# A change to a kernel

A Trainium2 kernel in raw Bass. Each change is traced through the code before it is run; then its result is given, and at the end why.

## The inputs

From the reference program:

~~~python
D_MODEL = 2048
BATCH = 1
SEQ = 512
DEPTH = 2
N_EVEN = (DEPTH + 1) // 2
N_ODD = DEPTH // 2
RWKV_WIDTH = D_MODEL // 2
RWKV_HEAD = 64
RWKV_HEADS = RWKV_WIDTH // RWKV_HEAD
RWKV_LORA = 64
S5_WIDTH = D_MODEL // 2
S5_GROUP = 16
S5_GROUPS = S5_WIDTH // S5_GROUP
S5_STATE = 64
A_IN = 4 * RWKV_WIDTH + 2 * RWKV_LORA
B_IN = 2 * S5_WIDTH
EVEN_IN = A_IN + B_IN
EVEN_MIX = RWKV_WIDTH + S5_WIDTH
MLA_HEADS = 16
QK_NOPE = 128
QK_ROPE = 64
V_HEAD = 128
Q_LORA = 512
KV_LORA = 512
MLA_WIDTH = MLA_HEADS * V_HEAD
ODD_IN = Q_LORA + KV_LORA + QK_ROPE + MLA_WIDTH
ROPE_BASE = 10000.0
Q_BLOCK = 128
NORM_EPS = 1e-6
LNX_EPS = 64e-5
kernel_name = 'hybrid_rwkv7_s5_mla_trunk'
~~~

The reference program's inputs, by name, type and shape:

~~~text
x: float32 [1, 512, 2048]
c: float32 [1, 2048]
positions: int32 [1, 512]
ev_ada_w: float32 [1, 2048, 6144]
ev_ada_b: float32 [1, 6144]
ev_norm_pre: float32 [1, 2048]
ev_norm_post: float32 [1, 2048]
ev_w_in: float32 [1, 2048, 6272]
ev_mu: float32 [1, 4224]
ev_w0: float32 [1, 1024]
ev_w2: float32 [1, 64, 1024]
ev_a0: float32 [1, 1024]
ev_a2: float32 [1, 64, 1024]
ev_k_k: float32 [1, 1024]
ev_k_a: float32 [1, 1024]
ev_r_k: float32 [1, 1024]
ev_lnx_g: float32 [1, 1024]
ev_lnx_b: float32 [1, 1024]
ev_lam_re: float32 [1, 64, 64]
ev_lam_im: float32 [1, 64, 64]
ev_log_dt: float32 [1, 64]
ev_b_re: float32 [1, 64, 64, 16]
ev_b_im: float32 [1, 64, 64, 16]
ev_c_re: float32 [1, 64, 16, 64]
ev_c_im: float32 [1, 64, 16, 64]
ev_d: float32 [1, 1024]
ev_glu_w: float32 [1, 1024, 1024]
ev_glu_b: float32 [1, 1024]
ev_w_out: float32 [1, 2048, 2048]
od_ada_w: float32 [1, 2048, 6144]
od_ada_b: float32 [1, 6144]
od_norm_pre: float32 [1, 2048]
od_norm_post: float32 [1, 2048]
od_w_in: float32 [1, 2048, 3136]
od_q_norm: float32 [1, 512]
od_w_q_up: float32 [1, 512, 3072]
od_kv_norm: float32 [1, 512]
od_w_kv_up: float32 [1, 512, 4096]
od_w_out: float32 [1, 2048, 2048]
~~~

## The kernel

This version passes the check below. Parts that the changes do not touch are left out, as marked.

~~~python
import concourse.bass as bass
from concourse import mybir
from contextlib import ExitStack
import numpy as np
F32 = mybir.dt.float32
F32R = mybir.dt.float32r
ALU = mybir.AluOpType
ACT = mybir.ActivationFunctionType
AX = mybir.AxisListType
P = 128
D = 2048
L = 512
# ... lines 13 to 17 left out
CH = 64
NC = L // CH
LEVELS = 6
# ... lines 21 to 51 left out
class Chain:
    def __init__(self, eng, sem):
        self.eng, self.sem, self.base, self.n = eng, sem, 0, 0
# ... lines 55 to 59 left out
    def wait(self):
        self.eng.wait_ge(self.sem, self.base + self.n)
    def enter(self, i, per, first=0):
        self.saved, self.per = self.base + self.n, per
        self.base, self.n = i * per + (self.saved - first * per), 0
# ... lines 65 to 67 left out
class Banks:
    def __init__(self, banks):
        self.banks, self.jobs = banks, []
    def add(self, key, reader):
        self.jobs.append((key, reader))
    def number(self, key):
        return [k for k, _ in self.jobs].index(key) + 1
    def engine(self, key):
        return dict(self.jobs)[key]
    def copies(self, key):
        who = self.engine(key)
        return [k for k, r in self.jobs if r == who].index(key) + 1
    def total(self, who):
        return sum(r == who for _, r in self.jobs)
    def bank(self, key):
        return self.banks[(self.number(key) - 1) % len(self.banks)]
    def before(self, key):
        n = self.number(key) - 1 - len(self.banks)
        return self.jobs[n][0] if n >= 0 else None
def rwkv_jobs():
    jobs = Banks(range(6))
    for u in range(2):
        jobs.add(("decay", u), "act")
        jobs.add(("rate", u), "act")
    for u in range(2):
        jobs.add(("norm", u), "dve")
    for u in range(2):
        jobs.add(("bonus", u), "dve")
        for x in "bk":
            for c in range(0, NC, 2):
                jobs.add(("pairs", x, u, c), "dve")
        for x in "bkv":
            for c in range(0, NC, 4):
                jobs.add(("turn", x, u, c), "act")
    for n in range(LEVELS):
        for u in range(2):
            for c in range(0, NC, 4):
                jobs.add(("at", n, u, c), "dve")
        for u in range(2 if n else 0):
            for c in range(0, NC, 4):
                if n < LEVELS - 1:
                    jobs.add(("inv", n, u, c), "dve")
                jobs.add(("invT", n, u, c), "dve")
    for c in range(NC):
        for x, who in (("w", "act"), ("u", "act"), ("s", "dve")):
            for u in range(2):
                jobs.add((x, c, u), who)
    for x in ("mean", "var"):
        for u in range(2):
            jobs.add((x, u), "dve" if x == "mean" else "act")
    return jobs
# ... lines 119 to 122 left out
def s5_count(turn, key, among=tuple(S5_JOBS)):
# ... lines 124 to 140 left out
def attention_jobs():
    jobs = Banks(range(6))
    for a in range(2):
        jobs.add(("qn", a), "act")
        jobs.add(("qp", a), "dve")
        jobs.add(("key", a), "act")
    for a in range(2):
        for b in range(TT):
            jobs.add(("s", a, b), "act")
    for n in range(2):
        jobs.add(("v", n), "act")
    for a in range(2):
        for b in range(TT):
            jobs.add(("pt", a, b), "dve")
    assert len(jobs.jobs) % 6 == 0
    return jobs
def trunk(nc, A, out):
    ctx = ExitStack()
    with ctx:
# ... lines 160 to 171 left out
        def sem(name):
            return ctx.enter_context(nc.semaphore(name))
# ... lines 174 to 185 left out
        ident = sb("ident", [P, P])
# ... lines 187 to 219 left out
        tri = sb("tri", [P, 3 * CH])
        corner = sb("corner", [P, LEVELS + 1, P])
        two = lambda name, shape: [sb(f"{name}{u}", shape) for u in range(2)]
# ... lines 223 to 228 left out
        grow = two("grow", [P, NC, CH + 1])
        bonus = two("bonus", [P, L])
        ra = two("ra", [P, NC, 3 * CH])
        wu = two("wu", [P, 2, P])
        state = two("state", [P, 2, P])
        b_t, k_t, v_t = two("b_t", [P, NC, P]), two("k_t", [P, NC, P]), two("v_t", [P, NC, P])
# ... lines 235 to 238 left out
        rb, rk = zip(*[[sb(f"{n}{u}", [P, NC, 3 * CH]) for n in ("rb", "rk_")] for u in range(2)])
        b_d, k_d, v_d = two("b_d", [P, NC, P]), two("k_d", [P, NC, P]), two("v_d", [P, NC, P])
        inv, at_inv, inv_t = b_d, k_d, v_d
        rj = rwkv_jobs()
# ... lines 243 to 293 left out
        here = top[0]
        cq = sb("cq", [P, 8, L])
        ktmp = sb("ktmp", [P, L])
        pos = sb("pos", [P, L], mybir.dt.int32)
        r1, r2, rms_kv = sb("r1", [P, L]), sb("r2", [P, L]), sb("rms_kv", [P, L])
        assert top[0] <= keep + 80 * 1024
        top[0] = here
        probs = [sb(f"probs{a}", [P, TT, L]) for a in range(2)]
        qn, qp, key9 = ([sb(f"{n}{a}", [P, L]) for a in range(2)] for n in ("qn", "qp", "key"))
        v9 = sb("v9", [P, TT, 2 * P])
        assert top[0] <= keep + 80 * 1024
        top[0] = keep + 144 * 1024
        pt9 = [sb(f"pt9{n}", [P, L]) for n in range(2)]
        neg_tri = sb("neg_tri", [P, P])
        stat = sum_parts
        aj = attention_jobs()
        mix_tiles = y6[:, :, :].rearrange("p a (b t) -> p (a b) t", t=L)
        ps = [ctx.enter_context(nc.psum_tensor(f"ps{i}", [P, 512], F32)) for i in range(8)]
        def col(name, i, n=1):
            o = COLS[name][0]
            return cols[:, o + i:o + i + n]
        def rcol(name, i, j=0, step=1, rows=slice(0, P)):
            o, n = COLS[name]
            return cols[rows, o:o + n // step * step].rearrange("p (a b) -> p a b", b=step)[:, i, j:j + 1]
        raw_full = [sem(f"raw_full{s}") for s in range(2)]
        hi_ready, lo_ready, piece_used = sem("hi_ready"), sem("lo_ready"), sem("piece_used")
        phase_over = sem("phase_over")
        dve_chain, act_chain = sem("dve_chain"), sem("act_chain")
        cols_in, ident_in, x_in, gb_in, gp1_in = (sem(n) for n in (
            "cols_in", "ident_in", "x_in", "gb_in", "gp1_in"))
        consts_set, csilu_set = sem("consts_set"), sem("csilu_set")
        ada1_full = [sem(f"ada1_full{s}") for s in range(A_SLOTS)]
        ada2_full = [sem(f"ada2_full{s}") for s in range(2)]
        ada1_used, ada2_used = sem("ada1_used"), sem("ada2_used")
        acc_ready, mod_sums, mod_ready = sem("acc_ready"), sem("mod_sums"), sem("mod_ready")
        x_normed, x_turned, z_scaled = sem("x_normed"), sem("x_turned"), sem("z_scaled")
        z_ready, root_done = sem("z_ready"), sem("root_done")
        proj_out = sem("proj_out")
        mixed = sem("mixed")
        res_stored = [sem(f"res_stored{s}") for s in range(2)]
        u_stored = [sem(f"u_stored{s}") for s in range(2)]
# ... lines 335 to 341 stand in the diff
            "norm_root", "bonus_ready", "bonus_in", "operands", "v_blocks", "state_zero"))
        y_out, y_centred, y_squared = sem("y_out"), sem("y_centred"), sem("y_squared")
        y_ready, y_copied, y_normed, y_summed = (sem(n) for n in (
            "y_ready", "y_copied", "y_normed", "y_summed"))
        mix_stored = sem("mix_stored")
        s5_in, d_in, ucm_in, kpad_ready, u_grouped, zeros_set = (sem(n) for n in (
            "s5_in", "d_in", "ucm_in", "kpad_ready", "u_grouped", "zeros_set"))
        s_job, s_act = sem("s_job"), sem("s_act")
        s5_angle, s5_sine, s5_mag = sem("s5_angle"), sem("s5_sine"), sem("s5_mag")
        w_ready, x_ready, w3_in = sem("w_ready"), sem("x_ready"), [sem(f"w3_in{n}") for n in range(2)]
        gy_stored = sem("gy_stored")
        gy_in, sgt_in = ([sem(f"{n}{s}") for s in range(2)] for n in ("gy_in", "sgt_in"))
        gy_split, glu_out, glu_mixed = sem("gy_split"), sem("glu_out"), sem("glu_mixed")
        mix_in, mix_split, out_read, h_in, out_scaled, squares_summed = (sem(n) for n in (
            "mix_in", "mix_split", "out_read", "h_in", "out_scaled", "squares_summed"))
        h_ready, h_stored = sem("h_ready"), sem("h_stored")
        rope_in, angle, rope_sine = sem("rope_in"), sem("angle"), sem("rope_sine")
        in1_read, key_rotated, key_folded = (sem(n) for n in (
            "in1_read", "key_rotated", "key_folded"))
        c_squared, c_summed, c_root, c_hi, c_split = (sem(n) for n in (
            "c_squared", "c_summed", "c_root", "c_hi", "c_split"))
        a_job, a_act, a_dve = sem("a_job"), sem("a_act"), sem("a_dve")
        max_ready, probs_ready, o_ready, o_read = (sem(n) for n in (
            "max_ready", "probs_ready", "o_ready", "o_read"))
        block = ctx.enter_context(nc.Block())
        def load_piece(sp, k, n):
            s = n % 2
            if isinstance(k, int) and k == 0 and n < 2:
                pass
            else:
                sp.wait_ge(hi_ready, k * 2 + (n - 1))
                sp.wait_ge(lo_ready, k * 2 + (n - 1))
            sp.dma_start(raw[s][:, :], A["ws"][k + n // 2, s]).then_inc(raw_full[s], 16)
        def split_hi(act, k, n):
            s = n % 2
            act.wait_ge(raw_full[s], k * 16 + (n // 2 + 1) * 16)
            if not (isinstance(k, int) and k == 0 and n < 2):
                act.wait_ge(piece_used, k * 2 + (n - 1))
            act.activation(whi[s][:, :], raw[s][:, :], ACT.Copy).then_inc(hi_ready, 1)
        def split_lo(pool, k, n):
            s = n % 2
# ... lines 383 to 400 left out
        def _(sp):
            sp.dma_start(cols[:, :], A["cols"]).then_inc(cols_in, 16)
            sp.dma_start(ident[:, :], A["ident"]).then_inc(ident_in, 16)
# ... lines 404 to 456 left out
            for name, buf in (("blk1", blk1), ("starts", starts), ("tri", tri), ("corner", corner)):
# ... lines 458 to 460 left out
            with sp.Fori(0, FT // 2 - 1) as k:
                sp.wait_ge(r_job, k * len(rj.jobs) + rj.number(("rate", 1)))
# ... lines 463 to 465 left out
                sp.wait_ge(r_dve, k * rj.total("dve") + (1 + rj.copies(("bonus", 1))))
# ... lines 467 to 471 left out
            sp.wait_ge(r_dve, (FT // 2 - 1) * rj.total("dve") + 1 + rj.copies(("invT", LEVELS - 1, 1, 4)))
# ... lines 473 to 524 left out
            store_h(h1_d, 0)
            sp.wait_ge(phase_over, 3 * 5)
            sp.dma_start(pos[:, :], A["pos"].partition_broadcast(P)).then_inc(rope_in, 16)
            sp.dma_start(rope_c[:, :], A["rope_c"]).then_inc(rope_in, 16)
            sp.dma_start(fold[:, :], A["fold"]).then_inc(rope_in, 16)
            sp.dma_start(neg_tri[:, :], A["neg_tri"]).then_inc(rope_in, 16)
            load_piece(sp, 0, P_IN1 + 2)
            with sp.Fori(0, 12) as k:
                load_piece(sp, k, P_IN1 + 3)
                load_piece(sp, k, P_IN1 + 4)
            with sp.Fori(0, 8) as k:
                load_piece(sp, k, P_UP + 2)
                load_piece(sp, k, P_UP + 3)
            for first, end in ((0, 2), (2, 7)):
                with sp.Fori(first, end) as k:
                    load_piece(sp, k, P_OUT1 + 2)
                    load_piece(sp, k, P_OUT1 + 3)
                if first == 0:
                    sp.wait_ge(mix_split, 2 * KT)
                    sp.dma_start(x6[:, :, :], h1_d.rearrange("(a p) d -> p a d", p=P)).then_inc(h_in, 16)
            store_h(out[0], 1)
            sp.wait_ge(h_stored, 32 * TT)
        @block.gpsimd
        def _(pool):
            pool.memset(ones[:, :], 1.0).then_inc(consts_set, 1)
            with pool.Fori(0, P_GLU // 2) as k:
                split_lo(pool, k, 0)
                split_lo(pool, k, 1)
            split_lo(pool, P_GLU // 2, 0)
            pool.wait_ge(phase_over, 6)
            for b in (v_d, b_d, k_d):
                for u in range(2):
                    pool.memset(b[u][:, :, :], 0.0).then_inc(blocks_zero, 1)
            pool.sem_inc(y_ready, 2)
            with pool.Fori(0, FT // 2) as k:
                for u in range(2):
                    pool.wait_ge(exp_done, k * 2 + (u + 1))
                    pool.wait_ge(bonus_in, k * 2 + (u + 1))
                    for h in range(2):
                        rows, blk = slice(64 * h, 64 * h + 64), slice(64 * h, 64 * h + 64)
                        pool.tensor_tensor(
# ... lines 566 to 571 stand in the diff
                    pool.tensor_tensor(y_t[u], y_t[u], bonus[u][:, :], ALU.add).then_inc(y_summed, 1)
                    pool.wait_ge(y_summed, k * 2 + (u + 1))
                    pool.wait_ge(sg_in[u], k * 16 + 16)
                    pool.tensor_tensor(sg[u][:, :], y_t[u], sg[u][:, :], ALU.mult).then_inc(y_ready, 1)
            pool.wait_ge(phase_over, 3 * 3)
            for zeros in (kpad[0][:, :, :], kpad[1][:, :, :], xst[:, :, 0:1]):
                pool.memset(zeros, 0.0).then_inc(zeros_set, 1)
            split_lo(pool, P_GLU // 2, 1)
            with pool.Fori(P_GLU // 2 + 1, N_PIECES // 2) as k:
                split_lo(pool, k, 0)
                split_lo(pool, k, 1)
        @block.scalar
        def _(act):
            ch = Chain(act, act_chain)
            act.wait_ge(cols_in, 16)
            act.activation(csilu[:, :], col("c", 0, 16), ACT.Silu).then_inc(csilu_set, 1)
            def norm_stage(layer, xt, ztmp, squares):
                if layer == 0:
                    act.wait_ge(x_in, 16)
                for t in range(TT):
                    if layer == 1:
                        act.wait_ge(h_ready, t + 1)
                    ch(act.activation(squares[t], xt[:, t, :], ACT.Square, accum_out=small[:, t:t + 1]))
                ch.wait()
                act.activation(small[:, 4:8], small[:, 0:4], ACT.Sqrt, bias=EPS,
                               scale=1.0 / D).then_inc(root_done, 1)
                if layer == 0:
                    split_hi(act, 0, 0)
                act.wait_ge(mod_ready, 3 * layer + 1)
                for k in range(KT):
                    act.wait_ge(x_turned, KT * layer + k + 1)
                    if k >= 2:
                        act.wait_ge(z_ready, KT * layer + k - 1)
                    act.activation(ztmp[:, k % 2, :], ps[2 + k % 2][:, :], ACT.Identity,
                                   bias=modc[layer][:, k:k + 1],
                                   scale=modc[layer][:, 16 + k:17 + k]).then_inc(z_scaled, 1)
            norm_stage(0, xt, ztmp, [w[:, :] for w in (*whi, *wlo)])
            over(act, 1)
            split_hi(act, 0, 1)
            act.wait_ge(piece_used, 1)
            act.activation(shift[:, 0, 1:257], ps[7][:, 0:256], ACT.Copy).then_inc(proj_out, 1)
# ... lines 613 to 623 left out
            def store_group(k, u, silu):
                act.wait_ge(mixed, k * 2 + (u + 2))
                if silu:
                    ch(act.activation(res[u][:, :, :], res[u][:, :, :], ACT.Silu))
                    ch.wait()
                act.dma_start(mixed_d[k * 2 + u].rearrange("j p t -> p j t"),
                              res[u][:, :, :]).then_inc(res_stored[u], 16)
            with act.Fori(0, 6) as k:
                ch.enter(k, 2)
# ... lines 633 to 636 left out
            with act.Fori(6, 8) as k:
                ch.enter(k, 4, 6)
# ... lines 639 to 642 left out
            def u_group(k, u, first):
# ... lines 644 to 653 left out
                ch.wait()
# ... lines 655 to 660 left out
            for k in range(10, 12):
                for u in range(2):
# ... lines 663 to 669 left out
                    ch.wait()
# ... lines 671 to 674 left out
            act.wait_ge(blocks_zero, 6)
            act.sem_inc(r_act, 1)
            with act.Fori(0, FT // 2) as k:
                ch.enter(k, 2)
                def job(key):
                    act.wait_ge(r_job, k * len(rj.jobs) + rj.number(key))
                    return ps[rj.bank(key)]
# ... lines 682 to 695 left out
                for u in range(2):
                    act.wait_ge(cum_done, k * 2 + (u + 1))
                    ch(act.activation(grow[u][:, :, 1:], cum[u][:, :].rearrange(
                        "p (c t) -> p c t", c=NC), ACT.Exp, scale=-DECAY))
                    act.activation(shrink[u][:, :], cum[u][:, :], ACT.Exp, scale=DECAY)\
                       .then_inc(exp_done, 1)
                for u in range(2):
                    for h in range(2):
                        act.activation(
                            v_d[u][64 * h:64 * h + 64, :, 64 * h:64 * h + 64],
                            rkv[u][64 * h:64 * h + 64, 2, :].rearrange("p (c t) -> p c t", c=NC),
                            ACT.Copy).then_inc(v_blocks, 1)
                act.wait_ge(y_ready, k * 2 + 2)
                for u in range(2):
                    for x, to in (("b", b_t), ("k", k_t), ("v", v_t)):
                        for c in range(0, NC, 4):
# ... lines 712 to 714 left out
                for u in range(2):
                    act.wait_ge(r_dve, k * rj.total("dve") + (1 + rj.copies(("bonus", u))))
                    act.activation(bonus[u][:, :], bonus[u][:, :], ACT.Identity,
                                   bias=rcol("lnxb", k, u, 2)).then_inc(bonus_ready, 1)
                for c in range(NC):
# ... lines 720 to 793 left out
            def act_turn(turn, b, f, g):
                if not isinstance(turn, int) and turn[1] == 0:
                    ch.enter(turn[0], 2, 1)
# ... lines 797 to 812 left out
            def out_group(layer, k, u, last=False):
# ... lines 814 to 819 left out
                ch.wait()
# ... lines 821 to 825 left out
            def out_stage(layer):
                if layer == 0:
                    act.wait_ge(glu_out, 4)
                    ch.wait()
                act.sem_inc(out_read, 2)
                turns = 3 if layer else 4
                with act.Fori(0, turns) as k:
                    ch.enter(k, 6)
# ... lines 834 to 847 left out
            act.sem_inc(in1_read, 2)
# ... lines 849 to 858 left out
            with act.Fori(0, 2) as k:
                ch.enter(k, 2)
# ... lines 861 to 864 left out
            for first, end in ((0, 2), (2, 4)):
                with act.Fori(first, end) as k:
                    ch.enter(k, 2, first)
# ... lines 868 to 880 left out
            act.sem_inc(a_act, aj.total("act"))
            with act.Fori(0, H // 2) as k:
                def job(key):
                    act.wait_ge(a_job, k * len(aj.jobs) + aj.number(key))
# ... lines 885 to 907 left out
        def _(pe):
# ... lines 909 to 1000 left out
            with pe.Fori(0, FT // 2) as k:
                def has_read(*keys):
                    for who, count in (("dve", r_dve), ("act", r_act)):
                        counts = [1 + rj.copies(x) for x in keys if rj.engine(x) == who]
                        if counts:
                            pe.wait_ge(count, k * rj.total(who) + max(counts))
                def bank(key, *needs):
                    old = rj.before(key)
                    has_read(*needs, *([] if old is None else [old]))
                    return ps[rj.bank(key)]
                def mm(out_ap, a, b, start, stop):
                    return pe.matmul(out_ap, a, b, start=start, stop=stop)
                pe.wait_ge(r_act, k * rj.total("act") + 1)
                pe.wait_ge(r_dve, k * rj.total("dve") + 1)
                for u in range(2):
                    pe.wait_ge(pair_in[u], k * 32 + 32)
                    for n, x in enumerate(("decay", "rate")):
                        b = bank((x, u))
                        mm(b[:, :], lora[u][:, n, :], lo_in[:, :], True, True).then_inc(r_job, 1)
                for u in range(2):
                    b = bank(("norm", u))
                    pe.wait_ge(mask_in, 64)
                    pe.wait_ge(key_squared, k * 2 + (u + 1))
                    mm(b[:, :], blk1[:, :], sq[u][:, :], True, True).then_inc(r_job, 1)
                for u in range(2):
                    b = bank(("bonus", u))
                    pe.wait_ge(bonus_in, k * 2 + (u + 1))
                    mm(b[:, :], blk1[:, :], bonus[u][:, :], True, True).then_inc(r_job, 1)
                    for x, src in (("b", b_d), ("k", k_d)):
                        for c in range(0, NC, 2):
                            b = bank(("pairs", x, u, c))
                            if x == "b":
                                pe.wait_ge(operands, k * 2 + (u + 1))
                            else:
                                pe.wait_ge(keys_decayed, k * 4 + (2 * u + 2))
                            for i in range(2):
                                last = mm(b[:, i * 192:i * 192 + 192], src[u][:, c + i, :],
                                          ra[u][:, c + i, :], True, True)
                            last.then_inc(r_job, 1)
                    for x, src in (("b", b_d), ("k", k_d), ("v", v_d)):
                        for c in range(0, NC, 4):
                            b = bank(("turn", x, u, c))
                            if x == "v":
                                pe.wait_ge(v_blocks, k * 4 + (2 * u + 2))
                            for i in range(4):
                                last = pe.transpose(b[:, i * P:(i + 1) * P],
                                                    src[u][:, c + i, :], ident[:, :])
                            last.then_inc(r_job, 1)
                for n in range(LEVELS):
                    for u in range(2):
                        for c in range(0, NC, 4):
                            b = bank(("at", n, u, c), ("pairs", "b", u, c + 2) if n == 0 else
                                     ("at", 0, u, c) if n == 1 else ("inv", n - 1, u, c))
                            for i in range(4):
                                if n == 0:
                                    last = pe.transpose(b[:, i * P:(i + 1) * P],
                                                        rb[u][:, c + i, CH:], ident[:, :])
                                else:
                                    last = mm(b[:, i * P:(i + 1) * P], rb[u][:, c + i, CH:],
                                              inv[u][:, c + i, :], True, True)
                            last.then_inc(r_job, 1)
# ... lines 1062 to 1067 stand in the diff
                                    t = inv_t[u][:, c + i, :]
                                    y = at_inv[u][:, c + i, :]
                                    last = mm(b[:, i * P:(i + 1) * P], *((t, y) if x == "inv" else (y, t)),
                                              True, True)
                                last.then_inc(r_job, 1)
                for c in range(NC):
                    old, new = c % 2, (c + 1) % 2
                    for u in range(2):
                        b = bank(("w", c, u), *([] if c else [("turn", "v", u, 4),
                                                              ("pairs", "k", u, 6)]))
                        mm(b[:, 0:P], rk[u][:, c, CH:], v_t[u][:, c, :], True, False)
                        if c:
                            has_read(("s", c - 1, u))
                        else:
                            pe.wait_ge(state_zero, k * 2 + 2)
                        mm(b[:, 0:P], ra[u][:, c, CH:], state[u][:, old, :], False, True)\
                            .then_inc(r_job, 1)
                    for u in range(2):
                        b = bank(("u", c, u), ("w", c, u),
                                 *([] if c else [("invT", LEVELS - 1, u, 4)]))
                        mm(b[:, 0:P], inv_t[u][:, c, :], wu[u][:, 0, :], True, True).then_inc(r_job, 1)
                    for u in range(2):
                        b = bank(("s", c, u))
                        mm(b[:, 0:P], ident[:, :], state[u][:, old, :], True, False)
                        mm(b[:, 0:P], k_t[u][:, c, :], v_t[u][:, c, :], False, False)
                        has_read(("u", c, u))
                        mm(b[:, 0:P], b_t[u][:, c, :], wu[u][:, 1, :], False, True)\
                            .then_inc(r_job, 1)
                    for u in range(2):
                        y = ps[6 + u][:, c * CH:(c + 1) * CH]
                        mm(y, state[u][:, old, :], ra[u][:, c, 0:CH], True, False)
                        mm(y, wu[u][:, 1, :], rb[u][:, c, 0:CH], False, False)
                        last = mm(y, v_t[u][:, c, :], rk[u][:, c, 0:CH], False, True)
                        if c == NC - 1:
                            last.then_inc(y_out, 1)
                for u in range(2):
                    b = bank(("mean", u))
                    pe.wait_ge(y_copied, k * 2 + (u + 1))
                    mm(b[:, :], blk1[:, :], y_t[u], True, True).then_inc(r_job, 1)
                for u in range(2):
                    b = bank(("var", u))
                    pe.wait_ge(y_squared, k * 2 + (u + 1))
                    mm(b[:, :], blk1[:, :], sq[u][:, :], True, True).then_inc(r_job, 1)
# ... lines 1111 to 1114 left out
            def turn_tables(turn, k, n):
                p = ps[S5_JOBS["uc"]]
                pe.wait_ge(u_grouped, k * 2 + (n + 1))
                for g in range(GB):
                    last = pe.matmul(p[:, g * C8:(g + 1) * C8], ugm[:, g, :], ident[0:C8, 0:C8],
# ... lines 1120 to 1122 left out
                for m in range(2):
                    p = ps[S5_JOBS[f"wv{m}"]]
                    for g in range(4):
                        last = pe.transpose(p[:, g * P:(g + 1) * P], wvt[:, 4 * m + g, :, :].rearrange(
                            "p j q -> p (j q)"), ident[:, :])
# ... lines 1128 to 1136 left out
            def pe_turn(turn, b, f, g):
# ... lines 1138 to 1169 left out
                for j in range(T8):
                    last = pe.matmul(p[:, j * C8:(j + 1) * C8], ycm[:, j, :], ident[0:C8, 0:C8],
# ... lines 1172 to 1228 left out
            with pe.Fori(0, H // 2) as k:
                def read9(*keys):
                    for who, count in (("dve", a_dve), ("act", a_act)):
                        turn = aj.total(who)
                        counts = [turn + aj.copies(x) for x in keys if aj.engine(x) == who]
                        if counts:
                            pe.wait_ge(count, k * turn + max(counts))
                def bank9(key, *needs):
                    old, counts = aj.before(key), {"dve": [], "act": []}
                    for x in (*needs, *([old] if old else [])):
                        counts[aj.engine(x)].append(aj.total(aj.engine(x)) + aj.copies(x))
                    if old is None:
                        x = aj.jobs[aj.number(key) - 1 - len(aj.banks)][0]
                        counts[aj.engine(x)].append(aj.copies(x))
                    for who, count in (("dve", a_dve), ("act", a_act)):
                        if counts[who]:
                            pe.wait_ge(count, k * aj.total(who) + max(counts[who]))
# ... lines 1246 to 1268 left out
                for a in range(2):
                    for b in range(TT):
# ... lines 1271 to 1273 left out
                        pe.matmul(p[:, q], ident[:, :], neg_tri[:, :], start=False, stop=False,
# ... lines 1275 to 1289 left out
                def turn_probs(i):
# ... lines 1291 to 1293 left out
                    for n in range(b + 1):
                        last = pe.transpose(p[:, n * P:(n + 1) * P], probs[a][:, b, n * P:(n + 1) * P],
                                            ident[:, :])
# ... lines 1297 to 1320 left out
        def _(dve):
# ... lines 1322 to 1324 left out
            ch.wait()
# ... lines 1326 to 1351 left out
            def finish_columns(layer, bank):
                m = modc[layer]
                ch(dve.tensor_tensor(m[:, :], bank[:, 0:32], col(f"ab{layer}", 0, 32), ALU.add))
                ch.wait()
                ch(dve.scalar_tensor_tensor(m[:, 16:32], m[:, 16:32], 1.0, col(f"pre{layer}", 0, 16),
                                            ALU.add, ALU.mult))
                ch.wait()
            def finish_gate(layer):
# ... lines 1360 to 1365 left out
                ch.wait()
                ch(dve.tensor_tensor(gp[layer][:, :], gp[layer][:, :], post_b[:, :], ALU.mult))
                ch.wait()
            def norm_x(layer, diag):
                dve.wait_ge(root_done, 2 * layer + 1)
                ch(dve.reciprocal(small[:, 8:12], small[:, 4:8]))
                ch.wait()
                for t in range(TT):
                    ch(dve.tensor_scalar(diag[:, t, :], ident[:, :], small[:, 8 + t:9 + t], None,
                                         ALU.mult))
                ch.wait()
                dve.sem_inc(x_normed, 1)
            def split_z(layer, ztmp):
                for k in range(KT):
                    dve.wait_ge(z_scaled, KT * layer + k + 1)
                    ch(dve.tensor_copy(zh[:, k, :], ztmp[:, k % 2, :]))
                    ch.wait()
# ... lines 1383 to 1390 left out
            dve.sem_inc(acc_ready, 1)
            dve.wait_ge(mod_sums, 1)
            finish_columns(0, ps[0])
            dve.sem_inc(mod_ready, 1)
# ... lines 1395 to 1398 left out
            ch.wait()
            def mix(j, out_ap, mu, o_inc=None):
                ch(dve.tensor_tensor(out_ap, shift[:, j, 0:L], shift[:, j, 1:], ALU.subtract))
                ch.wait()
# ... lines 1403 to 1412 left out
            for k in range(2):
                for u in range(2):
                    add_ada2(k, u, 4)
                    if k == 1 and u == 1:
                        dve.wait_ge(ada2_used, KT)
                        dve.sem_inc(acc_ready, 1)
# ... lines 1419 to 1421 left out
            dve.sem_inc(mod_ready, 1)
            ch(dve.memset(acc[:, :, :], 0.0))
            ch.wait()
            with dve.Fori(2, 8) as k:
                ch.enter(k, 6, 2)
# ... lines 1427 to 1434 left out
            dve.sem_inc(acc_ready, 1)
            dve.wait_ge(mod_sums, 3)
            finish_gate(1)
            dve.sem_inc(mod_ready, 1)
            dve.wait_ge(mod_sums, 4)
            finish_columns(1, ps[4])
            dve.sem_inc(mod_ready, 1)
# ... lines 1442 to 1445 left out
            ch.wait()
            dve.wait_ge(blocks_zero, 6)
            dve.wait_ge(mask_in, 64)
            def rwkv_turn(k):
                def read(key):
                    dve.wait_ge(r_job, k * len(rj.jobs) + rj.number(key))
                    return ps[rj.bank(key)]
                chunks = lambda ap: ap.rearrange("p (c t) -> p c t", c=NC)
# ... lines 1454 to 1456 left out
                for u in range(2):
                    b = read(("norm", u))
                    ch(dve.tensor_scalar(root[u][:, :], b[:, :], 1e-24, None, ALU.max))
                    ch.wait()
                    dve.sem_inc(norm_max, 1)
                    dve.sem_inc(r_dve, 1)
                for u in range(2):
                    dve.wait_ge(r_act, k * rj.total("act") + 1 + rj.copies(("decay", u)))
                    dve.tensor_tensor_scan(cum[u][:, :], starts[:, :], cum[u][:, :], 0.0,
                                           ALU.mult, ALU.add).then_inc(cum_done, 1)
                def keys(u):
# ... lines 1468 to 1470 left out
                    dve.wait_ge(r_act, k * rj.total("act") + 1 + rj.copies(("rate", u)))
# ... lines 1472 to 1474 left out
                    ch.wait()
# ... lines 1476 to 1479 left out
                    ch.wait()
                    ch(dve.scalar_tensor_tensor(bonus[u][:, :], r, rcol("rk", k, u, 2),
                                                kp[u][:, :], ALU.mult, ALU.mult))
                    ch(dve.tensor_tensor(bv[u][:, :], kn[u][:, :], rate[u][:, :], ALU.mult))
                    ch.wait()
                    dve.sem_inc(bonus_in, 1)
                def decayed(u):
                    dve.wait_ge(exp_done, k * 2 + (u + 1))
                    ch(dve.tensor_tensor(ra[u][:, :, 0:CH], chunks(rkv[u][:, 0, :]),
                                         grow[u][:, :, 1:], ALU.mult))
                    for h in range(2):
                        rows, blk = slice(64 * h, 64 * h + 64), slice(64 * h, 64 * h + 64)
                        ch(dve.scalar_tensor_tensor(
                            ra[u][rows, :, CH + 64 * h:CH + 64 * h + 64], chunks(kn[u][rows, :]),
                            -1.0, grow[u][rows, :, 0:CH], ALU.mult, ALU.mult))
                        ch(dve.tensor_tensor(b_d[u][rows, :, blk], chunks(bv[u][rows, :]),
                                             chunks(shrink[u][rows, :]), ALU.mult))
                    ch.wait()
                    dve.sem_inc(operands, 1)
                def take_pairs(u):
                    b = read(("bonus", u))
                    dve.tensor_tensor(bonus[u][:, :], b[:, :], rkv[u][:, 2, :], ALU.mult)\
                       .then_inc(r_dve, 1)
                    for x, to in (("b", rb), ("k", rk)):
                        for c in range(0, NC, 2):
                            b = read(("pairs", x, u, c))
                            dve.tensor_tensor(
                                to[u][:, c:c + 2, :], b[:, 0:384].rearrange("p (c s) -> p c s", c=2),
                                tri[:, :].unsqueeze(1).broadcast_to((P, 2, 3 * CH)), ALU.mult)\
                               .then_inc(r_dve, 1)
                keys(0)
                decayed(0)
                keys(1)
                dve.wait_ge(keys_decayed, k * 4 + 2)
                take_pairs(0)
                decayed(1)
                dve.wait_ge(keys_decayed, k * 4 + 4)
                take_pairs(1)
                quad = lambda b: b[:, :].rearrange("p (c s) -> p c s", c=4)
                eye = ident[:, :].unsqueeze(1).broadcast_to((P, 4, P))
                for u in range(2):
# ... lines 1521 to 1535 stand in the diff
                            b = read(("at", n, u, c))
                            dve.tensor_tensor(
                                at_inv[u][:, c:c + 4, :], quad(b),
                                corner[:, n, :].unsqueeze(1).broadcast_to((P, 4, P)), ALU.mult)\
                               .then_inc(r_dve, 1)
                    for u in range(2):
                        for c in range(0, NC, 4):
                            for x, to in (("inv", inv), ("invT", inv_t)) if n < LEVELS - 1 else \
                                    (("invT", inv_t),):
                                b = read((x, n, u, c))
                                t = to[u][:, c:c + 4, :]
                                dve.tensor_tensor(t, quad(b), t, ALU.add).then_inc(r_dve, 1)
                for c in range(NC):
                    for u in range(2):
                        b = read(("s", c, u))
                        dve.tensor_scalar(state[u][:, (c + 1) % 2, :], b[:, 0:P],
                                          grow[u][:, c, CH:], None, ALU.mult).then_inc(r_dve, 1)
                for u in range(2):
                    dve.wait_ge(y_out, k * 2 + (u + 1))
                    dve.tensor_copy(y_t[u], ps[6 + u][:, :]).then_inc(y_copied, 1)
                for u in range(2):
                    b = read(("mean", u))
                    ch(dve.scalar_tensor_tensor(y_t[u], b[:, :], -1.0 / HN, y_t[u],
                                                ALU.mult, ALU.add))
                    ch.wait()
                    dve.sem_inc(r_dve, 1)
                    dve.sem_inc(y_centred, 1)
                for u in range(2):
                    y = y_t[u]
                    dve.wait_ge(r_act, k * rj.total("act") + 1 + rj.copies(("var", u)))
                    ch(dve.reciprocal(root[u][:, :], root[u][:, :]))
                    ch.wait()
                    dve.scalar_tensor_tensor(y, y, rcol("lnxg", k, u, 2), root[u][:, :],
                                             ALU.mult, ALU.mult).then_inc(y_normed, 1)
# ... lines 1570 to 1576 stand in the diff
            def do(ins):
                ch(ins)
                ch.wait()
            def tt(o, a, b, op):
                do(dve.tensor_tensor(o, a, b, op))
            def ts(o, a, s1, op0, s2=None, op1=ALU.bypass):
                do(dve.tensor_scalar(o, a, s1, s2, op0, op1))
            def fraction(x, tmp):
                ts(tmp, x, MAGIC, ALU.add)
                ts(tmp, tmp, -MAGIC, ALU.add)
                tt(x, x, tmp, ALU.subtract)
            def to_turns(x, tmp):
                ts(tmp, x, 1.0 / TURN, ALU.mult, MAGIC, ALU.add)
                ts(tmp, tmp, -MAGIC, ALU.add)
                do(dve.scalar_tensor_tensor(x, tmp, -TURN_A, x, ALU.mult, ALU.add))
                do(dve.scalar_tensor_tensor(x, tmp, -TURN_B, x, ALU.mult, ALU.add))
                ts(x, x, 1.0 / TURN, ALU.mult, 0.5, ALU.min)
                ts(x, x, -0.5, ALU.max)
            e = [x[:, :] for x in e1]
            lam_re, lam_im = lam[:, 0, :], lam[:, 1, :]
            over_g = lambda ap: ap.unsqueeze(1).broadcast_to((P, NP, G))
            powers = expo[:, :].unsqueeze(2).broadcast_to((P, NP, G))
            dve.wait_ge(y_ready, FT + 2)
            dve.wait_ge(s5_in, 16 * 6)
            dve.wait_ge(s5_mag, 1)
            tt(e[1], lam_re, e[0], ALU.mult)
            tt(e[2], lam_im, e[0], ALU.mult)
            to_turns(e[2], e[6])
            tt(pw_re[:, :, :], over_g(e[1]), powers, ALU.mult)
            tt(pw_im[:, :, :], over_g(e[2]), powers, ALU.mult)
            fraction(pw_im[:, :, :], pt2[:, :, :])
            ts(mag8[:, :], e[1], float(T8), ALU.mult)
            ts(turn8[:, :], e[2], float(T8), ALU.mult)
            fraction(turn8[:, :], e[6])
            dve.sem_inc(s5_angle, 1)
            dve.wait_ge(s5_mag, 4)
            dve.wait_ge(s5_sine, 4)
            tt(pt2[:, :, :], pt2[:, :, :], pt2[:, :, :], ALU.mult)
            ts(pt2[:, :, :], pt2[:, :, :], -2.0, ALU.mult, 1.0, ALU.add)
            tt(pw_re[:, :, :], pt2[:, :, :], pt1[:, :, :], ALU.mult)
            do(dve.scalar_tensor_tensor(pw_im[:, :, :], pw_im[:, :, :], sign[:, 1:2], pt1[:, :, :],
                                        ALU.mult, ALU.mult))
# ... lines 1619 to 1643 left out
            over_c = lambda ap: ap.unsqueeze(2).broadcast_to((P, GB, C8))
            over_q = lambda ap: ap.unsqueeze(2).broadcast_to((P, GB, GP))
            def tables(turn, k, n):
                if turn is not None:
                    dve.wait_ge(s5_sine, k * 2 + (n + 4))
                tt(turn5[:, :, :], over_c(batch(turn8[:, :], k, n)),
                   count[:, :].unsqueeze(1).broadcast_to((P, GB, C8)), ALU.mult)
                fraction(turn5[:, :, :], turn5_tmp[:, :, :])
                dve.sem_inc(s5_angle, 1)
# ... lines 1653 to 1657 left out
                def outer(o, first, powers_n, one, two):
                    m = powers_n
                    shape = (P, GB, m, GP)
                    pr, pi = (ap[:, first:first + m, :].rearrange("p j (a b g) -> p a b g j", b=2, g=GB)
                              [:, k, n].unsqueeze(3).broadcast_to(shape)
                              for ap in (pw_re, pw_im))
                    one, two = (ap.unsqueeze(2).broadcast_to(shape) for ap in (one, two))
                    ch(dve.tensor_tensor(o, pr, one, ALU.mult))
                    ch(dve.tensor_tensor(wvt2[:, :, 0:m, :], pi, two, ALU.mult))
                    ch.wait()
# ... lines 1668 to 1674 left out
            def response(turn, k, n):
                ch(dve.tensor_tensor(t5f[0:GP, :, :],
                                     ident[0:GP, 0:GP].unsqueeze(1).broadcast_to((GP, GB, GP)),
# ... lines 1678 to 1682 left out
                ch.wait()
                do(dve.tensor_tensor(kpad[n][:, :, P:P + GP], kpad[n][:, :, P:P + GP],
                                     t5f[0:GP, :, :], ALU.add))
                dve.sem_inc(kpad_ready, 1)
# ... lines 1687 to 1692 left out
            def state5(turn, k, n):
# ... lines 1694 to 1698 left out
                ch.wait()
# ... lines 1700 to 1702 left out
                dve.sem_inc(x_ready, 1)
# ... lines 1704 to 1707 left out
                ch.wait()
                do(dve.tensor_tensor(xst[:, :, 1:], t5b[:, :, 0:C8 - 1], t5a[:, :, 0:C8 - 1],
                                     ALU.subtract))
                dve.sem_inc(x_ready, 1)
            def dve_turn(turn, b, f, g):
                if not isinstance(turn, int) and turn[1] == 0:
                    ch.enter(turn[0], 2 * 30, 1)
# ... lines 1715 to 1729 left out
            def split_tiles(first, n, tile, done):
                for i in range(n):
                    ch(dve.tensor_copy(zh[:, first + i, :], tile(i)))
                    ch.wait()
# ... lines 1734 to 1750 left out
            def take_group(layer, k, u):
# ... lines 1752 to 1756 left out
                ch.wait()
                dve.sem_inc(out_scaled, 1)
            def finish_layer(layer):
                dve.wait_ge(mix_split, KT * (layer + 1))
                with dve.Fori(0, 4) as k:
                    ch.enter(k, 8)
# ... lines 1763 to 1767 left out
                ch.wait()
                dve.sem_inc(squares_summed, 1)
                dve.wait_ge(root_done, 2 * layer + 2)
                ch(dve.reciprocal(small[:, 8:12], small[:, 4:8]))
                ch.wait()
# ... lines 1773 to 1785 left out
            dve.sem_inc(angle, 1)
# ... lines 1787 to 1793 left out
            for n, total in enumerate((r1, r2)):
                tt(total[:, :], cq[:, 4 * n, :], cq[:, 4 * n, :], ALU.mult)
                for i in range(4 * n + 1, 4 * n + 4):
                    tt(rms_kv[:, :], cq[:, i, :], cq[:, i, :], ALU.mult)
                    tt(total[:, :], total[:, :], rms_kv[:, :], ALU.add)
            dve.sem_inc(c_squared, 1)
# ... lines 1800 to 1814 left out
            dve.sem_inc(a_dve, aj.total("dve"))
            dve.sem_inc(o_read, 2)
            def attention_turn(k, split):
                def job(key):
                    dve.wait_ge(a_job, k * len(aj.jobs) + aj.number(key))
# ... lines 1820 to 1823 left out
                for i in range(10):
                    if i < 8:
# ... lines 1826 to 1830 left out
                        dve.sem_inc(max_ready, 1)
                    if i >= 2:
                        n = i - 2
                        a, b = divmod(n, TT)
                        dve.wait_ge(a_act, k * aj.total("act") + (aj.total("act") + aj.copies(("s", a, b))))
# ... lines 1836 to 1839 left out
                for i in range(8):
# ... lines 1841 to 1844 left out
                    if i in (5, 7):
# ... lines 1846 to 1849 left out
                        if split:
# ... lines 1851 to 1854 left out
                            ch.wait()
                            dve.tensor_tensor(lo, o, hi.bitcast(F32), ALU.subtract)\
                               .then_inc(mix_split, 1)
            with dve.Fori(0, FT // 2) as k:
                ch.enter(k, 26)
                attention_turn(k, True)
                ch.leave(FT // 2)
            with dve.Fori(FT // 2, H // 2) as k:
                ch.enter(k, 24, FT // 2)
# ... lines 1864 to 1870 left out
def arrange(i):
# ... lines 1872 to 1909 left out
    return {
        **lora_and_masks(f), **s5_layout(f),
        "ws": ws.reshape(N_PIECES // 2, 2, P, PIECE), "ada": np.ascontiguousarray(ada.transpose(0, 1, 3, 2, 4)),
        "cols": np.ascontiguousarray(cols), "ident": np.eye(P, dtype=np.float32),
# ... lines 1914 to 1924 left out
def lora_and_masks(f):
# ... lines 1926 to 1929 left out
    head, t = i // CH, i % CH
    tri = np.concatenate([t[:, None] <= np.arange(CH)[None],
                          (head[:, None] == head[None]) & (t[:, None] < t[None])], 1)
    corner = np.stack([(i[:, None] // (2 * m) == i[None] // (2 * m)) & (i[:, None] // m % 2 == 1)
                       & (i[None] // m % 2 == 0) for m in (2 ** n for n in range(LEVELS))], 1)
    corner = np.concatenate([corner, corner[:, :1].transpose(2, 1, 0)], 1)
    return {"lora": lora, "tri": tri.astype(np.float32), "corner": corner.astype(np.float32),
            "blk1": (head[:, None] == head[None]).astype(np.float32),
            "starts": np.tile((np.arange(L) % CH != 0).astype(np.float32), (P, 1))}
def s5_layout(f):
    half = np.repeat(np.array([1, -1], np.float32), NS)
    both = lambda a: np.concatenate([a, a], 0)
    step = np.broadcast_to(f("ev_log_dt")[0], (P, G))
# ... lines 1943 to 1946 left out
    swap = np.eye(P, dtype=np.float32)[(np.arange(P) + NS) % P]
# ... lines 1948 to 1965 left out
~~~

## The check

Each version is built for the chip and then run in the instruction-level simulator with its race detector on. The run must end, and the outputs must be finite and agree with the reference within bounds. A version can fail by a data race, a semaphore race, a deadlock, NaN or inf, wrong values, a read of memory that it has not written, or a refusal by the build. The simulator fills memory that was never written with NaN and refuses most reads of bytes that still belong to an earlier tile.

## Change 1, to the kernel above

~~~diff
--- before.py
+++ after.py
@@ -335,7 +335,8 @@
         mask_in = sem("mask_in")
         pair_in, sg_in = ([sem(f"{n}{u}") for u in range(2)] for n in ("pair_in", "sg_in"))
         r_job, r_dve, r_act = sem("r_job"), sem("r_dve"), sem("r_act")
-        blocks_zero, keys_decayed = sem("blocks_zero"), sem("keys_decayed")
+        blocks_zero, keys_decayed, inv_begun = (sem(n) for n in (
+            "blocks_zero", "keys_decayed", "inv_begun"))
         key_squared, cum_done, exp_done, norm_max = (sem(n) for n in (
             "key_squared", "cum_done", "exp_done", "norm_max"))
         norm_root, bonus_ready, bonus_in, operands, v_blocks, state_zero = (sem(n) for n in (
@@ -566,6 +567,17 @@
                             k_d[u][rows, :, blk], kp[u][rows, :].rearrange("p (c t) -> p c t", c=NC),
                             shrink[u][rows, :].rearrange("p (c t) -> p c t", c=NC), ALU.mult)\
                             .then_inc(keys_decayed, 1)
+                pool.wait_ge(keys_decayed, k * 4 + 4)
+                for u in range(2):
+                    pool.wait_ge(r_job, k * len(rj.jobs) + rj.number(("turn", "v", u, 4)))
+                    pool.wait_ge(r_dve, k * rj.total("dve") + (1 + rj.copies(("pairs", "b", u, NC - 2))))
+                    for c in range(0, NC, 4):
+                        over_4 = lambda m: m.unsqueeze(1).broadcast_to((P, 4, P))
+                        t = inv_t[u][:, c:c + 4, :]
+                        pool.tensor_tensor(t, rb[u][:, c:c + 4, CH:], over_4(corner[:, LEVELS, :]),
+                                           ALU.mult).then_inc(inv_begun, 1)
+                        pool.wait_ge(inv_begun, k * 8 + (4 * u + c // 2 + 1))
+                        pool.tensor_tensor(t, t, over_4(ident[:, :]), ALU.add).then_inc(inv_begun, 1)
                 for u in range(2):
                     pool.wait_ge(bonus_ready, k * 2 + (u + 1))
                     pool.wait_ge(y_normed, k * 2 + (u + 3))
@@ -1062,6 +1074,8 @@
                     for u in range(2 if n else 0):
                         for c in range(0, NC, 4):
                             for x in ("inv", "invT") if n < LEVELS - 1 else ("invT",):
+                                if n == 1:
+                                    pe.wait_ge(inv_begun, k * 8 + (4 * u + c // 2 + 2))
                                 b = bank((x, n, u, c), ("at", n, u, c),
                                          *([("invT", n - 1, u, c)] if n > 1 else []))
                                 for i in range(4):
@@ -1521,15 +1535,10 @@
                     for c in range(0, NC, 4):
                         b = read(("at", 0, u, c))
                         over_4 = lambda m: m.unsqueeze(1).broadcast_to((P, 4, P))
-                        t, t_t = inv[u][:, c:c + 4, :], inv_t[u][:, c:c + 4, :]
+                        t = inv[u][:, c:c + 4, :]
                         ch(dve.tensor_tensor(t, quad(b), over_4(corner[:, 0, :]), ALU.mult))
-                        ch(dve.tensor_tensor(t_t, rb[u][:, c:c + 4, CH:], over_4(corner[:, LEVELS, :]),
-                                             ALU.mult))
                         ch.wait()
-                        ch(dve.tensor_tensor(t, t, eye, ALU.add))
-                        ch(dve.tensor_tensor(t_t, t_t, eye, ALU.add))
-                        ch.wait()
-                        dve.sem_inc(r_dve, 1)
+                        dve.tensor_tensor(t, t, eye, ALU.add).then_inc(r_dve, 1)
                 for n in range(1, LEVELS):
                     for u in range(2):
                         for c in range(0, NC, 4):
@@ -1570,7 +1579,7 @@
             dve.sem_inc(r_dve, 1)
             dve.sem_inc(y_normed, 2)
             with dve.Fori(0, FT // 2) as k:
-                ch.enter(k, 44)
+                ch.enter(k, 32)
                 rwkv_turn(k)
                 ch.leave(FT // 2)
             over(dve, 3)
~~~

### Trace

1. Hunks, in order.
   - Semaphores: `inv_begun` is added beside `blocks_zero` and `keys_decayed`.
   - Pool: after the `keys_decayed` products there is a block that waits on `keys_decayed`, `r_job` and `r_dve`, then writes `inv_t[u]` (the same buffer as `v_d[u]`) from `rb`, `corner[:, 6, :]` and `ident`, with 8 increments of `inv_begun` per turn.
   - PE: at level `n == 1` there is a wait on `inv_begun` before each `inv`/`invT` job.
   - DVE: the level-0 block loses both `t_t` instructions, and its identity add for `inv` now carries `r_dve` itself.
   - DVE chain: `ch.enter(k, 44)` becomes `ch.enter(k, 32)`.

2. Names and bounds. `corner` is `[P, LEVELS + 1, P]`, so index 6 is the last of 7. `inv_t`, `rb` and `ident` are bound in `trunk` before the Pool block. With `NC = 8`, c takes 0 and 4, so `c:c + 4` stays inside 8. `rb[u][:, c:c+4, CH:]` is `[P, 4, 128]`, since 3*64 - 64 = 128. Both masks are broadcast to `(P, 4, P)`. All shapes agree.

3. Engine legality. The Pool operands are `rb`, `corner`, `ident` and `inv_t`, all made by `sb` and so in SBUF. The Trainium skill bars GpSimd from PSUM; the only PSUM value at level 0 is `quad(b)`, which stays on DVE. The operands are the ones DVE's removed instructions used, and Pool already does `tensor_tensor` with MULT and ADD on such buffers.

4. Does Pool overwrite `v_d` while others still use it? The aliasing is `inv, at_inv, inv_t = b_d, k_d, v_d`. In a turn, `v_d[u]` is written by ACT (`v_blocks`) and read by PE in the jobs `("turn","v",u,0)` and `("turn","v",u,4)`. Pool waits for `r_job >= k*len + number(("turn","v",u,4))`. PE's increment sits on the last transpose of that job, and the skill says matmuls start and complete in program order, so both turn jobs of this u have finished reading. PE issued them behind `v_blocks >= k*4 + 2u + 2`, so ACT's two copies for u are complete too: values 2 and 4 for k=0, 6 and 8 for k=1. Pool's initial memset precedes ACT through `act.wait_ge(blocks_zero, 6)`. The overwrite is ordered.

5. Is `rb[u]` complete when Pool reads it? DVE writes it in `take_pairs(u)`, two chunks per instruction, each carrying `r_dve`. Pool waits for `1 + copies(("pairs","b",u,6))`. The DVE jobs run norm0, norm1, bonus0, pairs b0 (4), pairs k0 (4), bonus1, pairs b1 (4). For u=0 the copy number is 7, so the wait is 8 on turn 0. For u=1 it is 16, so 17. The DVE code increments in that order: two norms by `sem_inc`, then `take_pairs(0)`, then `take_pairs(1)`; the leading 1 is `dve.sem_inc(r_dve, 1)` before the loop. Chunks 0 to 7 of `rb[u]` are there.

6. `corner` and `ident` on Pool have no direct DMA wait. DVE runs `dve.wait_ge(mask_in, 64)` before any RWKV turn, and Pool's `r_dve` wait follows DVE increments made after it, so `corner` is covered transitively. `ident` was used by DVE in `norm_x` for layer 0 and by PE in the turn jobs Pool waited for; their own `ident_in` waits are in left-out lines. That order also reaches Pool.

7. The `inv_begun` counts. In turn k the product for (u,c) makes `k*8 + 4u + c//2 + 1`, and the identity add makes one more.
   - (0,0): 1, 2
   - (0,4): 3, 4
   - (1,0): 5, 6
   - (1,4): 7, 8

   Turn 1 starts from 8, and the final turn is the same at `(FT//2-1)*8`. Pool waits for its own product before the in-place add, which covers the skill's warning that consecutive Pool instructions are not a barrier between cores. PE waits for 2, 4, 6, 8. Can a later product's increment meet an earlier add's wait? The add for (0,0) and the product for (0,4) are adjacent with no wait between. The skill gives per-core FIFO and completion only when all eight cores are done, so the add completes no later than the product, and 2 means the add. One engine is the only incrementer.

8. PE's consumers of `inv_t`. The first is the level-1 `inv`/`invT` matmul, behind the new wait placed before `bank` for both x. The level-1 `at` job reads `rb` and `inv` only. Levels n > 1 need `("invT", n-1, u, c)`, a DVE write after PE's level-1 result. The `u` jobs need the last `invT`. No reader precedes the Pool write.

9. DVE's in-place add into `inv_t` at level 1, `dve.tensor_tensor(t, quad(b), t, ALU.add)`, waits for `r_job` of `("invT",1,u,c)`. PE issued that job after `inv_begun`, so Pool to PE to DVE is a full chain, for reads and writes.

10. DVE level 0. The product into `inv` goes through `ch`, `ch.wait()` covers it, and then the add signals `r_dve` on completion. That increment also releases the PSUM bank: the only read of `b` was the product, already waited for. PE's `("at",1,u,c)` needs `("at",0,u,c)`, which now means the add has landed. DVE's own later read of `inv` follows PE's level-1 `inv` job, which follows `at` at level 1. One `r_dve` per job remains, so `rj.total("dve")` still holds.

11. Chain count. There are 4 (u,c) pairs, each formerly 4 chained instructions, now 1. That removes 12, and 44 - 12 = 32 matches the new constant, so `base` advances correctly between turns.

12. Could there be a cycle? Pool's new waits need PE up to `turn v 1 4` and DVE up to `pairs b 1 6`. DVE's `take_pairs(1)` needs `keys_decayed >= k*4 + 4`, which Pool has produced before the block; the added wait has the same value and 2 x 2 increments meet it. PE's turn jobs need ACT, whose copies sit behind `y_ready >= k*2 + 2`: 2 from the initial `sem_inc`, afterwards from Pool's previous turn. None needs `inv_begun` of the same turn. PE first stalls on it at level 1, past all that Pool waits for. `bonus_ready` and `y_normed` come later, as before.

13. Reuse across turns. ACT writes `v_d` in turn k+1 after its `var` jobs of turn k, which PE issued after all `inv_t` reads and after `inv_begun >= k*8 + 8`. DVE rewrites `rb` in turn k+1 after level-1 results of turn k, so Pool's reads are done. SP's wait on the last `invT` also lies after every Pool read of `corner`.

14. Off-diagonal blocks of `v_d` must stay zero for the next turn. The `corner` mask at index 6 keeps only neighbours inside pairs, and `ident` is diagonal, so Pool writes zeros there. The values equal the removed DVE ones.

15. Weighing. No fault was found. The riskiest new access is Pool's write of `inv_t` over `v_d`, closed by `pool.wait_ge(r_job, ... ("turn", "v", u, 4))` before it and `pe.wait_ge(inv_begun, ...)` after it. What remains is the left-out code, such as a further alias of these buffers. The forecast is a pass.

Verdict before the run: it passes the check (chance of passing: 94 in 100).

### Result

The version passed the check.

## Why change 1 passed

A near version failed with a data race:

~~~text
RaceCondition: Serialization hazard (Pool instruction with Q7 core 0 reading SBUF partitions 64-79 then Pool instruction with Q7 core 4 reading SBUF partitions 64-79): the earlier instruction is Pool instruction #88 and engine Pool is only synchronized with Pool instructions through #86 when the current instruction issues; two Q7 cores both reading, or both writing, the same 16 SBUF partitions at the same time can corrupt data and hang the Pool engine (seen on trn2 hardware). Make the Pool engine wait for the earlier instruction's completion before it issues the current one.
Earlier instruction:
[cut]
~~~

From that version to this one:

~~~diff
--- before.py
+++ after.py
@@ -568,4 +568,5 @@
                             shrink[u][rows, :].rearrange("p (c t) -> p c t", c=NC), ALU.mult)\
                             .then_inc(keys_decayed, 1)
+                pool.wait_ge(keys_decayed, k * 4 + 4)
                 for u in range(2):
                     pool.wait_ge(r_job, k * len(rj.jobs) + rj.number(("turn", "v", u, 4)))
~~~

The place most likely to break is where Pool's instructions change start partition. The `keys_decayed` products run on `rows` of 64 partitions, so for `h = 1` the operands start at partition 64 and Q7 core 0 reads 64-79. The new `inv_t` instructions start at partition 0 and cover 128 partitions, so core 4 reads 64-79.

`pool.wait_ge(keys_decayed, k * 4 + 4)` holds Pool until all four products of the turn are complete.

In the near version that line is missing. The first new instruction, for `u = 0`, waits only for `("turn", "v", 0, 4)` and `("pairs", "b", 0, NC - 2)`. On PE and DVE these lie behind `keys_decayed` at `k * 4 + 2`, which covers the two products of `u = 0`. The message fits: synchronized through #86, hazard with #88. So #86 is likely the last product of `u = 0`, and #88 the `h = 1` product of `u = 1`.

The rule that decides is the message's: two cores may not both read, or both write, the same 16 partitions at once. The GPSIMD page adds that consecutive Pool instructions are no barrier between cores.

Before the change, Pool's next instructions came behind `y_normed` of the same turn, which DVE raises after its own `dve.wait_ge(keys_decayed, k * 4 + 4)`.

On a chip. No chip run of this version is shown, and a pass in the simulator leaves that open.

The trace in hindsight. The forecast was right, but not for the reason that decides the case. Step 12 met the deciding wait and tested it only as a possible cycle ("the added wait has the same value"). Step 7 applied the warning about Q7 cores only to the product and add inside the new block. No step compared the start partitions of the `h = 1` products with those of the new instructions, and step 15 named the `inv_t` write as the riskiest access. The counts hold: waits 8 and 17, `inv_begun` 2, 4, 6, 8, chain 32. Step 6 rests partly on left-out `ident_in` waits. The pass settles step 15's doubt about further aliases for the simulator.

To carry over. When full-height Pool instructions are added behind Pool instructions that start at partition 64, check for a wait on the last of those before the first new one, because a different Q7 core then serves the same 16 partitions.
